# A change to a kernel

A Trainium2 kernel in raw Bass. Each change is traced through the code before it is run; then its result is given, and at the end why.

## The inputs

From the reference program:

~~~python
D_MODEL = 1024
BATCH = 1
SEQ = 512
DEPTH = 1
CHUNK = 64
HEAD_DIM = 64
N_HEADS_SB = 8
N_HEADS_CA = 8
D_SB = N_HEADS_SB * HEAD_DIM
D_CA = N_HEADS_CA * HEAD_DIM
D_MIX = D_SB + D_CA
QUERY_BLOCK = 128
LEFT_CHUNKS = 8
BAND = (LEFT_CHUNKS + 1) * CHUNK
REL_CLIP = 128
N_GROUPS = 4
EXPERTS_PER_GROUP = 8
TOP_K = 2
D_EXPERT = 256
LN_EPS = 1e-5
DEEPNORM_ALPHA = (2.0 * DEPTH) ** 0.25
DEEPNORM_BETA = (8.0 * DEPTH) ** -0.25
kernel_name = "hybrid_stickbreak_chunkrel_hmoe_deepnorm"
_drawn_inputs = setup_inputs
def setup_inputs(seed: int = 0) -> dict:
    key = jax.random.key(seed)
    ks = jax.random.split(key, 16)
    f32 = jnp.float32
    d = D_MODEL
    x = jax.random.normal(ks[0], (BATCH, SEQ, d), f32)
    w_in = jax.random.normal(ks[1], (DEPTH, d, 3 * D_SB + 3 * D_CA), f32) * d ** -0.5
    col_scale = jnp.concatenate([
        jnp.ones((2 * D_SB,), f32), jnp.full((D_SB,), DEEPNORM_BETA, f32),
        jnp.ones((2 * D_CA,), f32), jnp.full((D_CA,), DEEPNORM_BETA, f32)])
    w_in = w_in * col_scale
    w_out = jax.random.normal(ks[2], (DEPTH, D_MIX, d), f32) * D_MIX ** -0.5 * DEEPNORM_BETA
    rel_bias = jax.random.normal(ks[3], (DEPTH, N_HEADS_CA, 2 * REL_CLIP + 1), f32) * 0.1
    ln1_g = 1.0 + 0.01 * jax.random.normal(ks[4], (DEPTH, d), f32)
    ln1_b = 0.01 * jax.random.normal(ks[5], (DEPTH, d), f32)
    w_group = jax.random.normal(ks[6], (DEPTH, d, N_GROUPS), f32) * d ** -0.5
    b_group = 0.01 * jax.random.normal(ks[7], (DEPTH, N_GROUPS), f32)
    w_expert = jax.random.normal(ks[8], (DEPTH, N_GROUPS, d, EXPERTS_PER_GROUP), f32) * d ** -0.5
    b_expert = 0.01 * jax.random.normal(ks[9], (DEPTH, N_GROUPS, EXPERTS_PER_GROUP), f32)
    eshape = (DEPTH, N_GROUPS, EXPERTS_PER_GROUP)
    w_gate = jax.random.normal(ks[10], eshape + (d, D_EXPERT), f32) * d ** -0.5
    w_up = jax.random.normal(ks[11], eshape + (d, D_EXPERT), f32) * d ** -0.5 * DEEPNORM_BETA
    w_down = jax.random.normal(ks[12], eshape + (D_EXPERT, d), f32) * D_EXPERT ** -0.5 * DEEPNORM_BETA
    ln2_g = 1.0 + 0.01 * jax.random.normal(ks[13], (DEPTH, d), f32)
    ln2_b = 0.01 * jax.random.normal(ks[14], (DEPTH, d), f32)
    return {"x": x, "w_in": w_in, "w_out": w_out, "rel_bias": rel_bias,
            "ln1_g": ln1_g, "ln1_b": ln1_b, "w_group": w_group, "b_group": b_group,
            "w_expert": w_expert, "b_expert": b_expert, "w_gate": w_gate, "w_up": w_up,
            "w_down": w_down, "ln2_g": ln2_g, "ln2_b": ln2_b}
def setup_inputs(seed=0):
    import zlib
    import numpy as np
    out = dict(_drawn_inputs(seed))
    spreads = {}
    factors = {'rel_bias': 8.0,
     'ln1_g': 4.53,
     'ln1_b': 4.153,
     'b_group': 8.0,
     'b_expert': 8.0,
     'ln2_g': 5.481,
     'ln2_b': 5.744}
    for name, (base, spread) in spreads.items():
        noise = np.random.default_rng([zlib.crc32(name.encode()), seed]).standard_normal(out[name].shape)
        drawn = base * np.exp(spread * noise) if base else spread * noise
        out[name] = __import__('jax').numpy.asarray(drawn.astype(out[name].dtype))
    for name, factor in factors.items():
        out[name] = (out[name] * factor).astype(out[name].dtype)
    return out
~~~

## The kernel

This version passes the check below. Parts that the changes do not touch are left out, as marked.

~~~python
from contextlib import ExitStack
import concourse.bass as bass
from concourse import mybir
F32 = mybir.dt.float32
F32R = mybir.dt.float32r
BF16 = mybir.dt.bfloat16
I32 = mybir.dt.int32
ALU = mybir.AluOpType
ACT = mybir.ActivationFunctionType
AX = mybir.AxisListType
P = 128
NEG = -1e30
# ... lines 13 to 16 left out
def build(nc, x, w_in, w_out, rel_bias, ln1_g, ln1_b, w_group, b_group, w_expert, b_expert,
          w_gate, w_up, w_down, ln2_g, ln2_b, out):
    DEPTH, D, _ = w_in.shape
    S = x.shape[1]
    T = S // P
    KD = D // P
# ... lines 23 to 26 left out
    HEADS_CA = rel_bias.shape[1]
    REL = rel_bias.shape[2]
    CLIP = REL // 2
    G = w_group.shape[2]
    EG = w_expert.shape[3]
    E = G * EG
    F = w_gate.shape[4]
    FB = F // P
    ALPHA = (2.0 * DEPTH) ** 0.25
    SCALE = DH ** -0.5
    SLOTS = 64
# ... lines 38 to 53 left out
    with ExitStack() as ctx:
        base = (nc.sbuf_base + 63) // 64 * 64
        top = [base]
        def at(name, shape, dt, offset):
            return nc.alloc_sbuf_tensor_at(name, shape, dt, offset=offset)
# ... lines 59 to 62 left out
            return (n + 31) // 32 * 32
        def sb(name, shape, dt=F32):
            t = at(name, shape, dt, top[0])
            top[0] += size(shape, dt)
            return t
        def sem(name):
            return ctx.enter_context(nc.semaphore(name))
        hx = sb("hx", [P, T, D])
        gain_off = top[0]
        gain = sb("gain", [P, D])
# ... lines 73 to 78 stand in the diff
        nmean = sb("nmean", [P, 2 * T])
        row_sq = sb("row_sq", [P, 2 * T])
        std = sb("std", [P, 2 * T])
        rstd = sb("rstd", [P, 2 * T])
# ... lines 83 to 88 stand in the diff
        idx_get = sb("idx_get", [SLOTS, XES], I32)
        idx_put = sb("idx_put", [SLOTS, 2], I32)
        iota_i = sb("iota_i", [P, SLOTS], I32)
        iota_f = sb("iota_f", [P, SLOTS])
        iota_big = sb("iota_big", [P, EG])
        before = sb("before", [P, P], BF16)
        ones = sb("ones", [P, P], BF16)
        ids_i = sb("ids_i", [P, 2, T, 2], I32)
        ids_f = sb("ids_f", [P, 2, T, 2])
        ids_at = sb("ids_at", [P, 2 * T, 2, E])
        logit = sb("logit", [P, T, G + E])
        gmax = sb("gmax", [P, T])
        gdif = sb("gdif", [P, T, G])
        gexp = sb("gexp", [P, T, G])
# ... lines 103 to 107 left out
        gone = sb("gone", [P, T, G])
        picked = sb("picked", [P, T, G, EG])
# ... lines 110 to 121 left out
        ranked = at("ranked", [P, 2, T, E], F32, y_rows_off)
# ... lines 123 to 130 left out
        arena = (top[0] + 63) // 64 * 64
        top[0] = arena
# ... lines 133 to 135 left out
        bias = sb("bias", [P, HEADS_CA, S])
        turned = at("turned", [P, HEADS_CA, NEAR], F32, top[0])
# ... lines 138 to 147 left out
        mask_off = top[0]
# ... lines 149 to 151 left out
        arena_end = top[0] = max(top[0], arena + RING * SLOT + XES * D * 4 + 5 * 1024)
        at_rank = at("at_rank", [P, 2 * T, SLOTS], F32, y_rows_off + 1024)
        line = at("line", [HEADS_CA, LINE], F32, mask_off)
        rb = at("rb", [HEADS_CA, REL], F32, mask_off + 4096)
        assert top[0] <= nc.sbuf_usable_end, (top[0], nc.sbuf_usable_end)
        gate_w, up_w, down_w = [], [], []
        for r in range(RING):
            o = arena + r * SLOT
            gate_w.append(at(f"gate_w{r}", [P, KD, F], F32, o))
            up_w.append(at(f"up_w{r}", [P, KD, F], F32, o + KD * F * 4))
            down_w.append(at(f"down_w{r}", [P, FB, D], F32, o + 2 * KD * F * 4))
        last_slot = arena + (RING - 1) * SLOT
        gain2 = at("gain2", [P, D], F32, last_slot)
        shift2 = at("shift2", [P, D], F32, last_slot + D * 4)
        xe_off = arena + RING * SLOT
        xe = at("xe", [SLOTS, XES, D], F32, xe_off)
        top[0] = xe_off + XES * D * 4
        silu_g = sb("silu_g", [P, 2, F])
        hid = sb("hid", [SLOTS, 2, F])
        hidT = sb("hidT", [P, 2, FB, SLOTS])
        assert top[0] <= nc.sbuf_usable_end
        hT = at("hT", [P, KD, S], F32, arena_end - KD * S * 4)
        first_y = at("first_y", [P, T, D], F32, arena)
        second_y = at("second_y", [P, T, D], F32, arena + T * D * 4)
        bank = ctx.enter_context(nc.psum_tensor("bank", [P, 8, 512], F32))
        SC = bank[:, 0:2, :]
        TR = [bank[:, 2, :], bank[:, 3, :]]
        PQ, PK = bank[:, 4, :], bank[:, 5, :]
        PV = bank[:, 6, :]
        YT = bank[:, 7, :]
        XE = bank[:, 6, :].rearrange("p (c s) -> p c s", c=KD)
        GATE = [bank[0:SLOTS, 4 + i, 0:F] for i in range(2)]
        UP = [bank[SLOTS:2 * SLOTS, 4 + i, 0:F] for i in range(2)]
        HT = [bank[:, 2 + i, 0:FB * SLOTS].rearrange("p (b s) -> p b s", b=FB) for i in range(2)]
        DN = [[bank[j * SLOTS:(j + 1) * SLOTS, i, :] for j in range(2)] for i in range(2)]
# ... lines 187 to 197 left out
        s_sc = sem("s_sc")
        s_z = sem("s_z")
        s_fail = sem("s_fail"); s_masked = sem("s_masked"); s_scan = sem("s_scan"); s_one = sem("s_one")
        s_p = sem("s_p")
        s_mx = sem("s_mx"); s_nmx = sem("s_nmx"); s_inv = sem("s_inv")
        s_tr = [sem("s_tr0"), sem("s_tr1")]
        s_wT = [sem("s_wT0"), sem("s_wT1")]
        s_pv = [sem("s_pv0"), sem("s_pv1")]
        s_y = sem("s_y"); s_yt = sem("s_yt"); s_yTh = sem("s_yTh"); s_yTl = sem("s_yTl")
        s_mix = sem("s_mix")
# ... lines 208 to 213 stand in the diff
        s_onehot = sem("s_onehot"); s_rank = sem("s_rank"); s_passes = sem("s_passes")
        s_slots = sem("s_slots"); s_empty = sem("s_empty"); s_lower = sem("s_lower"); s_slotted = sem("s_slotted"); s_idx = sem("s_idx")
        s_xe0 = sem("s_xe0")
        s_gate_w = [sem(f"s_gate_w{r}") for r in range(RING)]
        s_up_w = [sem(f"s_up_w{r}") for r in range(RING)]
        s_down_w = [sem(f"s_down_w{r}") for r in range(RING)]
        s_gidx = sem("s_gidx"); s_pidx = sem("s_pidx")
        s_get = [sem(f"s_get{a}") for a in range(XES)]
        s_xeT = sem("s_xeT"); s_xeTs = sem("s_xeTs")
        s_gu = sem("s_gu"); s_silu = sem("s_silu"); s_prod = sem("s_prod")
# ... lines 224 to 227 left out
        s_scaled = sem("s_scaled")
# ... lines 229 to 249 left out
        def _(sp):
            for t in range(T):
                sp.dma_start(hx[:, t, :], x_v[:, t, :]).then_inc(s_x[t], 16)
# ... lines 253 to 258 left out
                src = bass.AP(w_in_v.tensor, w_in_v[:, n, 2 * D_SB:2 * D_SB + 1].offset,
                              [[3 * D, P], [3 * D_SB, 2], [1, D_SB]])
                sp.dma_start(raw[:, n % 2, :].rearrange("p (g j) -> p g j", g=2), src).then_inc(s_raw[n % 2], 16)
            for first_col, first_pair, pairs in ((0, 0, PAIRS_SB), (3 * D_SB, PAIRS_SB, PAIRS - PAIRS_SB)):
                with sp.Fori(0, pairs) as i:
                    for j in range(2):
                        chunk_free(FIRST_QK + 2 * first_pair + j + 2 * i)
                        sp.nop(nofuse=True)
                        src = w_in_v[:, :, ds(first_col + (1 - j) * D_SB + P * i, P)]
                        sp.dma_start(raw[:, j, :].rearrange("p (c m) -> p c m", c=KD), src).then_inc(s_raw[j], 16)
# ... lines 269 to 274 stand in the diff
                        sp.dma_start(w_route[:, :, 0:G], w_group[0].rearrange("(p c) g -> p c g", p=P)
                                     ).then_inc(s_rw, 16)
                        for g in range(G):
                            sp.dma_start(w_route[:, :, G + g * EG:G + (g + 1) * EG],
                                         w_expert[0, g].rearrange("(p c) e -> p c e", p=P)).then_inc(s_rw, 16)
            def expert_matrix(r, e, which):
                one = slice(e, e + 1) if isinstance(e, int) else ds(e, 1)
                if which == 0:
                    sp.dma_start(gate_w[r][:, :, :].rearrange("p c f -> p (c f)"),
                                 w_gate_v[:, one, :].rearrange("p e n -> p (e n)")).then_inc(s_gate_w[r], 16)
# ... lines 285 to 307 left out
            for t in range(T):
                sp.wait_ge(s_h, t + 1)
                sp.dma_start(h_v[:, t, :], hx[:, t, :]).then_inc(s_hst, 16)
# ... lines 311 to 331 left out
            sp.dma_start(gain2[:, :], everywhere(ln2_g[0], D)).then_inc(s_vec2, 16)
            sp.dma_start(shift2[:, :], everywhere(ln2_b[0], D)).then_inc(s_vec2, 16)
            sp.wait_ge(s_passes, 1)
            n_passes = sp.value_load(passes_i[0:1, 0:1], min_val=0, max_val=S // SLOTS)
# ... lines 336 to 347 left out
            for t in range(T):
                if t < T - 1:
                    sp.wait_ge(s_h, T + t + 1)
                else:
                    sp.wait_ge(s_last, 1)
                sp.dma_start(out_v[:, t, :], hx[:, t, :]).then_inc(s_out, 16)
            sp.wait_ge(s_out, 16 * T)
        @block.gpsimd
        def _(pool):
            pool.dma_start(rb[:, :], rel_bias[0]).then_inc(s_rb, 16)
            pool.memset(ident[:, :], 0.0).then_inc(s_ident, 1)
            pool.wait_ge(s_ident, 1)
            pool.affine_select(out=ident[:, :], in_=ident[:, :], compare_op=ALU.not_equal, fill=1.0, base=0,
# ... lines 361 to 366 stand in the diff
            pool.memset(eps[:, :], LN_EPS).then_inc(s_const, 1)
            pool.wait_ge(s_const, 5)
            pool.affine_select(out=before[:, :], in_=ones[:, :], compare_op=ALU.is_gt, fill=0.0, base=0,
                               pattern=[[1, P]], channel_multiplier=-1).then_inc(s_const, 1)
            pool.wait_ge(s_line, 2)
            pool.dma_start(line_dram, line[:, :]).then_inc(s_line_out, 16)
            pool.wait_ge(s_line_out, 16)
            pool.dma_start(turned[:, :, :], bass.AP(line_dram.tensor, 0, [[1, P], [LINE, HEADS_CA], [1, NEAR]])
                           ).then_inc(s_bias, 16)
# ... lines 376 to 386 left out
                    own = buf[:, b % 2, :, S - P:S]
                    pool.affine_select(out=own, in_=own, compare_op=ALU.is_gt, fill=none, base=0,
                                       pattern=[[0, 2], [-1, P]], channel_multiplier=1).then_inc(s_masked, 1)
            with pool.Fori(0, PAIRS_SB) as i:
                strictly_before(i, 0)
                strictly_before(i, 1)
                low_part(FIRST_QK + 4 + 2 * i, 0)
                strictly_before(i, 2)
                strictly_before(i, 3)
# ... lines 396 to 408 stand in the diff
            pool.wait_ge(s_idx, 1)
            pool.wait_ge(s_xe0, 1)
            def get(a, n, e):
                nc.gpsimd.tensor_copy(idx_get[:, a:a + 1], idx_all[:, 0, ds(e, 1)]).then_inc(s_gidx, 1)
                pool.wait_ge(s_gidx, n + 1)
                pool.nop(nofuse=True)
                pool.indirect_dma_start(
                    out=xe[:, a, :], out_offset=None, in_=h_dram,
                    in_offset=bass.IndirectOffsetOnAxis(ap=idx_get[:, a:a + 1], axis=0), bounds_check=S - 1,
                    oob_is_err=False).then_inc(s_get[a], 16)
            def put(q, n, e):
# ... lines 420 to 424 left out
                pool.indirect_dma_start(
                    out=y_dram, out_offset=bass.IndirectOffsetOnAxis(ap=idx_put[:, q:q + 1], axis=0),
                    in_=y_rows[0:SLOTS, q, :], in_offset=None, bounds_check=2 * S - 1,
# ... lines 428 to 452 left out
            n_passes = pool.value_load(passes_i[0:1, 0:1], min_val=0, max_val=S // SLOTS)
# ... lines 454 to 456 left out
                    pool.nop(nofuse=True)
                    with pool.Fori(0, E) as e:
                        n = E * ps + e
                        get(0, n, e)
                        put(0, n, e)
                        pool.wait_ge(s_put[0], 16 * n + (16 - 8 * E))
                        pool.nop(nofuse=True)
            with pool.Else():
                pool.nop(nofuse=True)
# ... lines 466 to 472 stand in the diff
            act.sem_inc(s_scan, CREDIT_SCAN)
            for h in range(2):
                act.sem_inc(s_tr[h], CREDIT_TR)
                act.sem_inc(s_wT[h], CREDIT_WT)
                act.sem_inc(s_pv[h], CREDIT_PV)
            act.sem_inc(s_y, 1)
            act.sem_inc(s_z, CREDIT_Z)
            act.sem_inc(s_yt, 1)
            act.sem_inc(s_yTl, 1)
            def high_part(n, slot, use, used=None):
# ... lines 483 to 486 left out
                nc.scalar.activation(w_hi[:, slot, :], raw[:, slot, :], ACT.Copy).then_inc(s_hi, 1)
            def turned_x(c):
                act.wait_ge(s_xT, c + 1)
                nc.scalar.activation(xT_hi[:, c, :], bank[:, c, :], ACT.Copy).then_inc(s_xTh, 1)
# ... lines 491 to 501 left out
            for b in (4, 0, 2, 6):
                nc.scalar.activation(values[:, b % 4, (b // 4) * D_SB:(b // 4 + 1) * D_SB], bank[:, b, :],
                                     ACT.Copy).then_inc(s_vout_a, 1)
                if b == 4:
                    high_part(FIRST_QK + 1, 1, FIRST_QK // 2, (s_vused, CHUNKS_V))
            def k_high(i):
# ... lines 508 to 510 left out
                for h in range(2):
                    for half in range(2):
                        ins = nc.scalar.activation(k_hi[half * DH:(half + 1) * DH, h, :],
                                                   PK[h * DH:(h + 1) * DH, :], ACT.Copy)
                    ins.then_inc(s_khi, 1)
            def q_high(i):
                act.wait_ge(s_pq, i + 1)
                for h in range(2):
                    own = slice(h * DH, (h + 1) * DH)
                    ins = nc.scalar.activation(q_both[own, h, :], PQ[own, :], ACT.Copy, scale=SCALE)
# ... lines 521 to 525 left out
            def weights_out(i, o, h=0):
# ... lines 527 to 529 left out
                nc.scalar.activation(wT[:, h, 0:W[b]], TR[h][:, 0:W[b]], ACT.Copy).then_inc(s_wT[h], 1)
            def stick_factors(i, o):
# ... lines 532 to 535 left out
                nc.scalar.activation(fail[:, b % 2, :, S - W[b]:S], SC[:, :, 0:W[b]], ACT.Sigmoid, scale=-1.0
# ... lines 537 to 539 left out
            def soft_weights(i, o):
                b, u = ORDER[o], unit(i, o)
                act.wait_ge(s_nmx, u - UNITS * PAIRS_SB + 1)
                for h in range(2):
                    z = Z[:, b % 2, h, 0:W[b]]
                    ins = nc.scalar.activation(z, z, ACT.Exp, bias=nnear[:, b % 2, h:h + 1],
# ... lines 546 to 582 left out
            nc.scalar.preload_act_table_set("exp_and_others")
            pair(PAIRS_SB, SOFT, STICK)
            with act.Fori(PAIRS_SB + 1, PAIRS - 1) as i:
                pair(i, SOFT, SOFT)
            pair(PAIRS - 1, SOFT, SOFT)
            weights_out(PAIRS - 1, 2)
            soft_weights(PAIRS - 1, 3)
            weights_out(PAIRS - 1, 3)
            for n in range(FIRST_OUT + 2, CHUNKS):
                high_part(n, n % 2, n // 2, (s_oused, n - 1 - FIRST_OUT))
# ... lines 593 to 604 stand in the diff
                nc.scalar.activation(std[:, n:n + 1], row_sq[:, n:n + 1], ACT.Sqrt, bias=eps[:, 0:1], scale=1.0 / D
                                     ).then_inc(s_sqrt, 1)
            def centre_and_root(first):
                for n in range(first, first + T):
                    centre(n)
                    root(n)
            centre_and_root(0)
            for t in range(T):
                act.wait_ge(s_hT, t + 1)
                nc.scalar.activation(hT[:, 0:KD // 2, t * P:(t + 1) * P],
                                     bank[:, 2 * t, :].rearrange("p (c s) -> p c s", c=KD // 2), ACT.Copy
                                     ).then_inc(s_hTe_act, 1)
            act.wait_ge(s_route, 3)
# ... lines 618 to 627 stand in the diff
                    act.wait_ge(s_prod, n - 1)
                nc.scalar.activation(silu_g[SLOTS:2 * SLOTS, q, :], GATE[q], ACT.Silu).then_inc(s_silu, 1)
            def first_half_out(q, n, put_uses):
                act.wait_ge(s_dn, n + 1)
                if not isinstance(n, int) or n >= 2:
                    act.wait_ge(s_put[q], 16 * put_uses)
                nc.scalar.activation(y_rows[0:SLOTS, q, 0:D // 2], DN[q][0], ACT.Copy).then_inc(s_ya, 1)
            def step(n, q, put_uses, more=True):
# ... lines 636 to 642 stand in the diff
            with act.Fori(1, EXPERT_ROUNDS) as rd:
                for r in range(RING):
                    step(rd * RING + r, r % 2, rd * (RING // 2) + r // 2)
            for n in range(RING * EXPERT_ROUNDS, E):
                step(n, n % 2, n // 2, more=n + 1 < E)
            act.wait_ge(s_passes, 1)
            n_passes = act.value_load(passes_i[0:1, 0:1], min_val=0, max_val=S // SLOTS)
            with act.If(n_passes > 1):
                with act.Fori(1, n_passes) as ps:
                    with act.Fori(0, E) as e:
# ... lines 653 to 659 left out
        def _(dve):
# ... lines 661 to 664 left out
            for c in range(KD):
                dve.wait_ge(s_xTh, c + 1)
                nc.vector.tensor_tensor(xT_lo[:, c, :], bank[:, c, :], xT_hi[:, c, :].bitcast(F32),
                                        ALU.subtract).then_inc(s_xTl, 1)
            dve.wait_ge(s_bias, 16)
            nc.vector.tensor_copy(bias[:, :, S - NEAR:], turned[:, :, ::-1]).then_inc(s_bmask, 1)
            nc.vector.tensor_copy(bias[:, :, 0:S - NEAR],
# ... lines 672 to 674 left out
            nc.vector.memset(bias[0:P // 2, :, S - P // 2:], NEG).then_inc(s_bmask, 1)
# ... lines 676 to 678 left out
            nc.vector.tensor_scalar(iota_big[:, :], iota_f[:, 0:EG], BIG, None, ALU.add).then_inc(s_bmask, 1)
# ... lines 680 to 682 left out
            for b in (5, 1, 3, 7):
                nc.vector.tensor_copy(values[:, b % 4, (b // 4) * D_SB:(b // 4 + 1) * D_SB], bank[:, b, :]
                                      ).then_inc(s_vout_d, 1)
            def q_out(i):
                dve.wait_ge(s_qhi, i + 1)
                for h in range(2):
                    own, other = slice(h * DH, (h + 1) * DH), slice((1 - h) * DH, (2 - h) * DH)
                    ins = nc.vector.scalar_tensor_tensor(out=q_both[other, h, :], in0=PQ[own, :], scalar=SCALE,
                                                         in1=q_both[own, h, :].bitcast(F32), op0=ALU.mult,
# ... lines 692 to 710 left out
            def stick_weights(i, o):
# ... lines 712 to 714 left out
                for h in range(2):
                    f = fail[:, b % 2, h, keys][:, ::-1]
                    ins = nc.vector.tensor_tensor_scan(f, f, f, 1.0, ALU.mult, ALU.min)
# ... lines 718 to 721 left out
                nc.vector.tensor_tensor(z, z, fail[:, b % 2, :, S - W[b] + 1:S + 1], ALU.mult).then_inc(s_p, 1)
            def y_out(i, kind):
# ... lines 724 to 728 left out
                else:
                    dve.wait_ge(s_inv, unit(i + 1, 0) - first_u)
                    nc.vector.tensor_tensor(y_pair[:, :, :].rearrange("p t (h d) -> p t h d", h=2),
                                            PV.rearrange("p (t h d) -> p t h d", t=T, h=2),
                                            pinv[:, :, :].unsqueeze(3).broadcast_to([P, T, 2, DH]),
                                            ALU.mult).then_inc(s_y, 1)
            def pair_out(i):
                dve.wait_ge(s_yt, i + 2)
                nc.vector.tensor_scalar(yT_hi[:, ds(i, 1), :].rearrange("p c s -> p (c s)"), YT, 1.0, None,
                                        ALU.mult).then_inc(s_yTh, 1)
# ... lines 739 to 744 left out
            def biased(i, o):
# ... lines 746 to 748 left out
                heads = bias[:, ds(2 * i - 2 * PAIRS_SB, 2), S - W[b]:]
                nc.vector.tensor_tensor(Z[:, b % 2, :, 0:W[b]], SC[:, :, 0:W[b]], heads, ALU.add).then_inc(s_z, 1)
            def maximum(i, o):
                b, u = ORDER[o], unit(i, o)
                dve.wait_ge(s_z, u + 1 + CREDIT_Z)
                nc.vector.tensor_reduce(near[:, b % 2, :], Z[:, b % 2, :, 0:W[b]], AX.X, ALU.max).then_inc(s_mx, 1)
                dve.wait_ge(s_mx, u - first_u + 1)
                nc.vector.tensor_scalar(nnear[:, b % 2, :], near[:, b % 2, :], -1.0, None, ALU.mult
                                        ).then_inc(s_nmx, 1)
            def inverse(i, o):
# ... lines 759 to 762 left out
                nc.vector.reciprocal(pinv[:, b, :], psumd[:, b % 2, :]).then_inc(s_inv, 1)
# ... lines 764 to 810 left out
            with dve.Fori(PAIRS_SB + 1, PAIRS - 1) as i:
                pair(i, SOFT, SOFT)
            pair(PAIRS - 1, SOFT, SOFT)
            weights_out(PAIRS - 1, 2)
            inverse(PAIRS - 1, 3)
            weights_out(PAIRS - 1, 3)
            y_out(PAIRS - 1, SOFT)
            pair_out(PAIRS - 1)
            def mean(n):
# ... lines 820 to 833 stand in the diff
                                               in1=bank[:, 2 * t:2 * t + 2, :].rearrange("p b n -> p (b n)"),
                                               op0=ALU.mult, op1=ALU.add, accum_out=row_sum[:, t:t + 1]
# ... lines 836 to 850 stand in the diff
            def then(ins):
                steps[0] += 1
                ins.then_inc(s_route, 1)
                dve.wait_ge(s_route, steps[0])
            def across(a, n):
                return a.unsqueeze(2).broadcast_to([P, T, n])
            def iota(n):
                return iota_f[:, 0:n].unsqueeze(1).broadcast_to([P, T, n])
            def first_max(values_, best, index, n):
                then(nc.vector.tensor_tensor(same[:, :, 0:n], values_, across(best, n), ALU.is_equal))
                then(nc.vector.scalar_tensor_tensor(
# ... lines 862 to 869 stand in the diff
            glog = logit[:, :, 0:G]
            then(nc.vector.tensor_reduce(gmax[:, :], glog, AX.X, ALU.max))
            then(nc.vector.tensor_tensor(gdif[:, :, :], glog, across(gmax[:, :], G), ALU.subtract))
            first_max(glog, gmax[:, :], gidx[:, :], G)
            then(nc.vector.tensor_tensor(gone[:, :, :], iota(G), across(gidx[:, :], G), ALU.is_equal))
            then(nc.vector.tensor_tensor(picked[:, :, :, :],
                                         logit[:, :, G:].rearrange("p t (g e) -> p t g e", g=G),
                                         gone[:, :, :].unsqueeze(3).broadcast_to([P, T, G, EG]), ALU.mult))
            then(nc.vector.tensor_reduce(elog[:, :, :], picked[:, :, :, :].rearrange("p t g e -> p t e g"),
                                         AX.X, ALU.add))
            then(nc.vector.tensor_reduce(emax[:, 0, :], elog[:, :, :], AX.X, ALU.max))
            first_max(elog[:, :, :], emax[:, 0, :], eidx[:, 0, :], EG)
            then(nc.vector.tensor_tensor(eone[:, :, :], iota(EG), across(eidx[:, 0, :], EG), ALU.is_equal))
            then(nc.vector.scalar_tensor_tensor(out=elog[:, :, :], in0=eone[:, :, :], scalar=NEG, in1=elog[:, :, :],
                                                op0=ALU.mult, op1=ALU.add))
            then(nc.vector.tensor_reduce(emax[:, 1, :], elog[:, :, :], AX.X, ALU.max))
            first_max(elog[:, :, :], emax[:, 1, :], eidx[:, 1, :], EG)
            nc.vector.tensor_tensor(edif[:, :], emax[:, 1, :], emax[:, 0, :], ALU.subtract).then_inc(s_eexp, 1)
            then(nc.vector.scalar_tensor_tensor(
                out=expert[:, :, :], in0=gidx[:, :].unsqueeze(1).broadcast_to([P, 2, T]), scalar=float(EG),
                in1=eidx[:, :, :], op0=ALU.mult, op1=ALU.add))
# ... lines 891 to 893 left out
            nc.vector.tensor_tensor(chosen_b[:, :, :], chosen[:, 0, :, :], chosen[:, 1, :, :], ALU.add
                                    ).then_inc(s_onehot, 1)
            then(nc.vector.tensor_tensor(
                ids_at[:, :, :, :],
                chosen[:, :, :, :].rearrange("p k t e -> p (k t) e").unsqueeze(2).broadcast_to([P, 2 * T, 2, E]),
                ids_f[:, :, :, :].rearrange("p k t c -> p (k t) c").unsqueeze(3).broadcast_to([P, 2 * T, 2, E]),
                ALU.mult))
            dve.wait_ge(s_rank, 1)
            RK = bank[:, 1, 0:T * E].rearrange("p (t e) -> p t e", t=T)
            for k in range(2):
                ins = nc.vector.tensor_tensor(ranked[:, k, :, :], chosen[:, k, :, :], RK, ALU.mult)
            then(ins)
            then(nc.vector.tensor_reduce(rank[:, :, :], ranked[:, :, :, :], AX.X, ALU.add))
            def fill_slots(ps):
                nc.vector.tensor_tensor(
                    at_rank[:, :, :], iota_f[:, :].unsqueeze(1).broadcast_to([P, 2 * T, SLOTS]),
                    rank[:, :, :].rearrange("p k t -> p (k t)").unsqueeze(2).broadcast_to([P, 2 * T, SLOTS]),
                    ALU.is_equal).then_inc(s_slots, 1)
                dve.wait_ge(s_slotted, ps + 1)
                found = bank[0:SLOTS, 7, 0:2 * E].rearrange("p (c e) -> p c e", c=2)
                nc.vector.tensor_scalar(empty[:, :, :], found, 0.0, float(FAR), ALU.is_equal, ALU.mult
                                        ).then_inc(s_empty, 1)
                dve.wait_ge(s_empty, ps + 1)
                nc.vector.scalar_tensor_tensor(out=idx_all[:, :, :], in0=found, scalar=-1.0, in1=empty[:, :, :],
                                               op0=ALU.add, op1=ALU.add).then_inc(s_idx, 1)
            fill_slots(0)
            then(nc.vector.tensor_reduce(count_f[:, :], bank[:, 2, 0:E], AX.X, ALU.max))
            then(nc.vector.tensor_scalar(count_i[:, :], count_f[:, :], float(SLOTS - 1), None, ALU.add))
            nc.vector.tensor_single_scalar(passes_i[:, :], count_i[:, :], SLOTS.bit_length() - 1,
                                           ALU.logical_shift_right).then_inc(s_passes, 1)
            dve.wait_ge(s_gexp, 1)
            then(nc.vector.tensor_reduce(gsum[:, :], gexp[:, :, :], AX.X, ALU.add))
            then(nc.vector.reciprocal(gprob[:, :], gsum[:, :]))
            dve.wait_ge(s_eexp, 2)
            then(nc.vector.tensor_scalar(esum[:, :], eexp[:, :], 1.0, None, ALU.add))
            then(nc.vector.reciprocal(einv[:, :], esum[:, :]))
            then(nc.vector.tensor_tensor(gate[:, 0, :], einv[:, :], gprob[:, :], ALU.mult))
            then(nc.vector.tensor_tensor(gate[:, 1, :], eexp[:, :], gate[:, 0, :], ALU.mult))
# ... lines 932 to 938 stand in the diff
            def product(q, n):
                dve.wait_ge(s_silu, n + 1)
                if not isinstance(n, int) or n >= 2:
                    dve.wait_ge(s_hidT, n - 1)
                nc.vector.tensor_tensor(hid[:, q, :], silu_g[SLOTS:2 * SLOTS, q, :], UP[q], ALU.mult
                                        ).then_inc(s_prod, 1)
            def turned_out(q, n):
                dve.wait_ge(s_hidT, n + 1)
                if not isinstance(n, int) or n >= 2:
                    dve.wait_ge(s_dn, n - 1)
                nc.vector.tensor_copy(hidT[:, q, :, :], HT[q]).then_inc(s_hid, 1)
            def second_half_out(q, n, put_uses):
# ... lines 951 to 953 left out
                nc.vector.tensor_copy(y_rows[0:SLOTS, q, D // 2:], DN[q][1]).then_inc(s_yd, 1)
            def expert_step(n, q, put_uses, left=2):
                if left >= 2:
                    step(q, n + 2)
                if left >= 1:
                    product(1 - q, n + 1)
                second_half_out(q, n, put_uses)
                if left >= 1:
                    turned_out(1 - q, n + 1)
            step(0, 0)
# ... lines 964 to 971 stand in the diff
            for n in range(RING * EXPERT_ROUNDS, E):
                expert_step(n, n % 2, n // 2, left=E - 1 - n)
            n_passes = dve.value_load(passes_i[0:1, 0:1], min_val=0, max_val=S // SLOTS)
            with dve.If(n_passes > 1):
                with dve.Fori(1, n_passes) as ps:
                    dve.wait_ge(s_put[0], 16 * E * ps + (-8 * E))
                    dve.wait_ge(s_put[1], 16 * (E // 2))
                    nc.vector.tensor_scalar(rank[:, :, :], rank[:, :, :], float(-SLOTS), None, ALU.add
                                            ).then_inc(s_lower, 1)
                    dve.wait_ge(s_lower, ps)
                    fill_slots(ps)
                    with dve.Fori(0, E) as e:
                        n = E * ps + e
                        step(0, n)
                        product(0, n)
                        turned_out(0, n)
                        second_half_out(0, n, n + (-E // 2))
            with dve.Else():
# ... lines 990 to 995 stand in the diff
                                               in1=hx[:, t, :], op0=ALU.mult, op1=ALU.add).then_inc(s_res1, 1)
            add_first(0)
            for t in range(T):
                n = T + t
                dve.wait_ge(s_res1, t + 1)
                nc.vector.scalar_tensor_tensor(out=hx[:, t, :], in0=second_y[:, t, :], scalar=gate[:, 1, t:t + 1],
                                               in1=hx[:, t, :], op0=ALU.mult, op1=ALU.add,
                                               accum_out=row_sum[:, n:n + 1]).then_inc(s_res, 1)
                mean(n)
# ... lines 1005 to 1013 stand in the diff
            pe.wait_ge(s_ident, 2)
            for c in range(KD):
                for t in range(T):
                    if c == 0:
                        pe.wait_ge(s_x[t], 16)
                    mm = nc.tensor.transpose(bank[:, c, t * P:(t + 1) * P], hx[:, t, c * P:(c + 1) * P], ident[:, :])
                mm.then_inc(s_xT, 1)
            def split_products(dst, a_hi, a_lo, b_hi, b_lo, start, stop):
                nc.tensor.matmul(dst, a_hi, b_hi, start=start, stop=False)
                nc.tensor.matmul(dst, a_lo, b_hi, start=False, stop=False)
                return nc.tensor.matmul(dst, a_hi, b_lo, start=False, stop=stop)
            for c in range(KD):
                pe.wait_ge(s_lo, c + 1)
                for g in range(2):
                    for t in range(T):
# ... lines 1029 to 1032 left out
                        mm = split_products(bank[:, 4 * g + t, :], xT_hi[:, c, a], xT_lo[:, c, a],
# ... lines 1034 to 1101 left out
            def out_products(t, c):
                for j in range(2):
                    a = slice(t * P, (t + 1) * P)
                    n = slice(j * 512, (j + 1) * 512)
                    mm = split_products(bank[:, 2 * t + j, :], yT_hi[:, c, a], yT_lo[:, c, a],
# ... lines 1107 to 1169 left out
                if c < KD - 1:
                    mm.then_inc(s_oused, 1)
            def turn_h(t):
                pe.wait_ge(s_h, t + 1)
                for c in range(KD):
                    mm = nc.tensor.transpose(bank[:, 2 * t + c // 4, c % 4 * P:(c % 4 + 1) * P], hx[:, t, c::KD],
                                             ident[:, :])
                mm.then_inc(s_hT, 1)
            def route(t):
                pe.wait_ge(s_hTe_act, t + 1)
# ... lines 1180 to 1190 stand in the diff
            pe.wait_ge(s_const, 6)
            for t in range(T):
                for j in range(t + 1):
                    nc.tensor.matmul(bank[:, 1, t * E:(t + 1) * E], before[:, :] if j == t else ones[:, :],
                                     chosen_b[:, j, :], start=(j == 0), stop=(j == t))
            for t in range(T):
                mm = nc.tensor.matmul(bank[:, 2, 0:E], ones[:, :], chosen_b[:, t, :], start=(t == 0),
                                      stop=(t == T - 1))
            mm.then_inc(s_rank, 1)
            def slots(ps):
                pe.wait_ge(s_slots, ps + 1)
                for j in range(2 * T):
                    mm = nc.tensor.matmul(bank[0:SLOTS, 7, 0:2 * E], at_rank[:, j, :],
# ... lines 1204 to 1207 left out
            def turn_x(a, n, use):
                pe.wait_ge(s_get[a], 16 * use + 16)
                if not isinstance(n, int) or n > 0:
                    pe.wait_ge(s_xeTs, n)
                    pe.nop(nofuse=True)
                for c in range(KD):
                    mm = nc.tensor.transpose(XE[:, c, :], xe[:, a, c::KD], ident[0:SLOTS, 0:SLOTS])
                mm.then_inc(s_xeT, 1)
            def gate_up(q, n, r, use):
                pe.wait_ge(s_gate_w[r], 16 * use + 16)
                pe.wait_ge(s_up_w[r], 16 * use + 16)
                pe.wait_ge(s_xeTs, n + 1)
                if not isinstance(n, int) or n >= 2:
                    pe.wait_ge(s_prod, n - 1)
                for c in range(KD):
                    nc.tensor.matmul(GATE[q], xeT[:, q, c, :], gate_w[r][:, c, :], start=(c == 0), stop=(c == KD - 1))
                    mm = nc.tensor.matmul(UP[q], xeT[:, q, c, :], up_w[r][:, c, :], start=(c == 0),
                                          stop=(c == KD - 1))
                mm.then_inc(s_gu, 1)
            def turn_hidden(q, n):
# ... lines 1228 to 1231 left out
                for b in range(FB):
                    mm = nc.tensor.transpose(HT[q][:, b, :], hid[:, q, b * P:(b + 1) * P], ident[0:SLOTS, 0:SLOTS])
# ... lines 1234 to 1265 left out
            n_passes = pe.value_load(passes_i[0:1, 0:1], min_val=0, max_val=S // SLOTS)
# ... lines 1267 to 1277 left out
_INS = ["x", "w_in", "w_out", "rel_bias", "ln1_g", "ln1_b", "w_group", "b_group", "w_expert", "b_expert",
# ... lines 1279 to 1292 left out
~~~

## The check

Each version is built for the chip and then run in the instruction-level simulator with its race detector on. The run must end, and the outputs must be finite and agree with the reference within bounds. A version can fail by a data race, a semaphore race, a deadlock, NaN or inf, wrong values, a read of memory that it has not written, or a refusal by the build. The simulator fills memory that was never written with NaN and refuses most reads of bytes that still belong to an earlier tile. The race detector takes semaphore waits and drains, with what follows from them, as order. Queue order serves between TensorE's matmuls and transposes, except in the row-tile case below; on another engine it does not order a compute instruction's write after an earlier compute instruction's read, whatever the distance. It also counts as data races, when nothing orders them, two engines on one PSUM bank and 32-partition quadrant, reads included; two matmuls from different row tiles of one tiling mode into one bank and quadrant; and two Pool instructions in which different Q7 cores both read or both write the same 16 partitions, the cores being counted from each operand's start partition. A wait on an engine's compute instruction covers its earlier compute instructions. Most reads of SBUF or PSUM bytes last written under another tensor's name are refused, padding included.

## Change 1, to the kernel above

~~~diff
--- before.py
+++ after.py
@@ -73,6 +73,10 @@
         shift = sb("shift", [P, D])
         w_route = sb("w_route", [P, KD, G + E])
         b_route = sb("b_route", [P, G + E])
+        w_gained = sb("w_gained", [P, KD, G + E])
+        shift_dot = sb("shift_dot", [P, G + E])
+        gain_T = sb("gain_T", [P, KD])
+        shift_T = sb("shift_T", [P, KD])
         ident = sb("ident", [P, P])
         eps = sb("eps", [P, 1])
         row_sum = sb("row_sum", [P, 2 * T])
@@ -83,6 +87,8 @@
         y_rows_off = top[0]
         y_rows = sb("y_rows", [P, 2, D])
         squares = at("squares", [P, 2, D], F32, y_rows_off)
+        shifted_w = at("shifted_w", [P, KD, G + E], F32, top[0])
+        ones_f = at("ones_f", [P, P], F32, top[0] + 2048)
         xeT = sb("xeT", [P, 2, KD, SLOTS])
         idx_all = sb("idx_all", [SLOTS, 2, E], I32)
         empty = sb("empty", [SLOTS, 2, E])
@@ -208,6 +214,7 @@
         s_vec = sem("s_vec"); s_vec2 = sem("s_vec2")
         s_res = sem("s_res"); s_mean = sem("s_mean"); s_centred = sem("s_centred"); s_sq = sem("s_sq")
         s_sqrt = sem("s_sqrt"); s_rstd = sem("s_rstd"); s_gain = sem("s_gain"); s_h = sem("s_h")
+        s_gained = sem("s_gained"); s_dot = sem("s_dot"); s_broute = sem("s_broute"); s_xg = sem("s_xg"); s_norm2 = sem("s_norm2"); s_alpha = sem("s_alpha")
         s_hst = sem("s_hst"); s_hT = sem("s_hT"); s_hTe_act = sem("s_hTe_act"); s_hTe_dve = sem("s_hTe_dve"); s_logit = sem("s_logit")
         s_rw = sem("s_rw"); s_last = sem("s_last")
         s_route = sem("s_route"); s_gexp = sem("s_gexp"); s_eexp = sem("s_eexp")
@@ -269,6 +276,8 @@
                 if first_pair == 0:
                     sp.dma_start(gain[:, :], everywhere(ln1_g[0], D)).then_inc(s_vec, 16)
                     sp.dma_start(shift[:, :], everywhere(ln1_b[0], D)).then_inc(s_vec, 16)
+                    sp.dma_start(gain_T[:, :], ln1_g[0].rearrange("(p c) -> p c", p=P)).then_inc(s_rw, 16)
+                    sp.dma_start(shift_T[:, :], ln1_b[0].rearrange("(p c) -> p c", p=P)).then_inc(s_rw, 16)
                     sp.dma_start(b_route[:, 0:G], everywhere(b_group[0], G)).then_inc(s_rw, 16)
                     sp.dma_start(b_route[:, G:], everywhere(b_expert[0], E)).then_inc(s_rw, 16)
                     with nc.allow_non_contiguous_dma(reason="router weights, once, short rows"):
@@ -361,6 +370,7 @@
                                pattern=[[-1, P]], channel_multiplier=1).then_inc(s_ident, 1)
             pool.memset(fail[:, :, :, S:], 1.0).then_inc(s_one, 1)
             pool.memset(ones[:, :], 1.0).then_inc(s_const, 1)
+            pool.memset(ones_f[:, :], 1.0).then_inc(s_dot, 1)
             pool.iota(iota_i[:, :], pattern=[[1, SLOTS]], base=0, channel_multiplier=0).then_inc(s_const, 1)
             pool.iota(ids_i[:, :, :, 0], pattern=[[0, 2], [P, T]], base=1, channel_multiplier=1).then_inc(s_const, 1)
             pool.iota(ids_i[:, :, :, 1], pattern=[[S, 2], [P, T]], base=1, channel_multiplier=1).then_inc(s_const, 1)
@@ -396,13 +406,6 @@
                 low_part(FIRST_QK + 5 + 2 * i, 1)
             for n in range(FIRST_QK + 4 + 2 * PAIRS_SB, CHUNKS):
                 low_part(n, n % 2)
-            def shifted(n, vector=shift):
-                t = n % T
-                pool.wait_ge(s_gain, n + 1)
-                nc.gpsimd.tensor_tensor(hx[:, t, :], hx[:, t, :], vector[:, :], ALU.add).then_inc(s_h, 1)
-            pool.wait_ge(s_vec, 32)
-            for n in range(T):
-                shifted(n)
             pool.wait_ge(s_logit, T)
             pool.memset(xe[:, :, :], 0.0).then_inc(s_xe0, 1)
             pool.wait_ge(s_hst, 16 * T)
@@ -466,7 +469,9 @@
             pool.sem_inc(s_all, 1)
             pool.wait_ge(s_vec2, 32)
             for n in range(T, 2 * T - 1):
-                shifted(n, shift2)
+                t = n % T
+                pool.wait_ge(s_gain, t + 1)
+                nc.gpsimd.tensor_tensor(hx[:, t, :], hx[:, t, :], shift2[:, :], ALU.add).then_inc(s_h, 1)
         @block.scalar
         def _(act):
             nc.scalar.preload_act_table_set("sigmoid_and_others")
@@ -593,12 +598,9 @@
             def centre(n):
                 t = n % T
                 act.wait_ge(s_mean, n + 1)
-                nc.scalar.activation(hx[:, t, :], hx[:, t, :], ACT.Identity, bias=nmean[:, n:n + 1]
-                                     ).then_inc(s_centred, 1)
-                act.wait_ge(s_centred, n + 1)
                 if n % T >= 2:
                     act.wait_ge(s_sq, n - 1)
-                nc.scalar.activation(squares[:, t % 2, :], hx[:, t, :], ACT.Square,
+                nc.scalar.activation(squares[:, t % 2, :], hx[:, t, :], ACT.Square, bias=nmean[:, n:n + 1],
                                      accum_out=row_sq[:, n:n + 1]).then_inc(s_sq, 1)
             def root(n):
                 act.wait_ge(s_sq, n + 1)
@@ -618,10 +620,6 @@
             nc.scalar.activation(gexp[:, :, :], gdif[:, :, :], ACT.Exp).then_inc(s_gexp, 1)
             act.wait_ge(s_eexp, 1)
             nc.scalar.activation(eexp[:, :], edif[:, :], ACT.Exp).then_inc(s_eexp, 1)
-            act.wait_ge(s_hst, 16 * T)
-            act.wait_ge(s_hT, T)
-            for t in range(T):
-                nc.scalar.activation(hx[:, t, :], hx[:, t, :], ACT.Copy, scale=ALPHA).then_inc(s_scaled, 1)
             def silu(q, n):
                 act.wait_ge(s_gu, n + 1)
                 if not isinstance(n, int) or n >= 2:
@@ -636,7 +634,6 @@
                 if more:
                     silu(1 - q, n + 1)
                 first_half_out(q, n, put_uses)
-            act.wait_ge(s_scaled, T)
             silu(0, 0)
             for n in range(RING):
                 step(n, n % 2, n // 2)
@@ -820,14 +817,24 @@
                 dve.wait_ge(s_res, n + 1)
                 nc.vector.tensor_scalar(nmean[:, n:n + 1], row_sum[:, n:n + 1], -1.0 / D, None, ALU.mult
                                         ).then_inc(s_mean, 1)
-            def scaled(n, vector=gain):
-                t = n % T
+            def reciprocal(n):
                 dve.wait_ge(s_sqrt, n + 1)
                 nc.vector.reciprocal(rstd[:, n:n + 1], std[:, n:n + 1]).then_inc(s_rstd, 1)
                 dve.wait_ge(s_rstd, n + 1)
-                nc.vector.scalar_tensor_tensor(out=hx[:, t, :], in0=hx[:, t, :], scalar=rstd[:, n:n + 1],
-                                               in1=vector[:, :], op0=ALU.mult, op1=ALU.mult).then_inc(s_gain, 1)
-            dve.wait_ge(s_vec, 32)
+            def normalised(t):
+                reciprocal(t)
+                nc.vector.tensor_scalar(hx[:, t, :], hx[:, t, :], nmean[:, t:t + 1], rstd[:, t:t + 1],
+                                        ALU.add, ALU.mult).then_inc(s_h, 1)
+            dve.wait_ge(s_rw, 16 * (5 + G))
+            nc.vector.tensor_tensor(w_gained[:, :, :], w_route[:, :, :],
+                                    gain_T[:, :].unsqueeze(2).broadcast_to([P, KD, G + E]), ALU.mult
+                                    ).then_inc(s_gained, 1)
+            nc.vector.tensor_tensor(shifted_w[:, :, :], w_route[:, :, :],
+                                    shift_T[:, :].unsqueeze(2).broadcast_to([P, KD, G + E]), ALU.mult
+                                    ).then_inc(s_gained, 1)
+            dve.wait_ge(s_gained, 2)
+            nc.vector.tensor_reduce(shift_dot[:, :], shifted_w[:, :, :].rearrange("p c n -> p n c"), AX.X, ALU.add
+                                    ).then_inc(s_gained, 1)
             for t in range(T):
                 dve.wait_ge(s_mix, t + 1)
                 nc.vector.scalar_tensor_tensor(out=hx[:, t, :], in0=hx[:, t, :], scalar=ALPHA,
@@ -836,15 +843,15 @@
                                                ).then_inc(s_res, 1)
                 mean(t)
                 if t >= 2:
-                    scaled(t - 2)
+                    normalised(t - 2)
             def half_hT(t):
                 dve.wait_ge(s_hT, t + 1)
                 nc.vector.tensor_copy(hT[:, KD // 2:, t * P:(t + 1) * P],
                                       bank[:, 2 * t + 1, :].rearrange("p (c s) -> p c s", c=KD // 2)
                                       ).then_inc(s_hTe_dve, 1)
-            scaled(T - 2)
+            normalised(T - 2)
             half_hT(0)
-            scaled(T - 1)
+            normalised(T - 1)
             for t in range(1, T):
                 half_hT(t)
             steps = [0]
@@ -862,8 +869,11 @@
                     out=cand[:, :, 0:n], in0=same[:, :, 0:n], scalar=-BIG,
                     in1=iota_big[:, 0:n].unsqueeze(1).broadcast_to([P, T, n]), op0=ALU.mult, op1=ALU.add))
                 then(nc.vector.tensor_reduce(index, cand[:, :, 0:n], AX.X, ALU.min))
+            dve.wait_ge(s_dot, 2)
+            nc.vector.tensor_tensor(b_route[:, :], b_route[:, :], bank[:, 0, T * (G + E):(T + 1) * (G + E)], ALU.add
+                                    ).then_inc(s_broute, 1)
+            dve.wait_ge(s_broute, 1)
             dve.wait_ge(s_logit, T)
-            dve.wait_ge(s_rw, 16 * (3 + G))
             LG = bank[:, 0, 0:T * (G + E)].rearrange("p (t n) -> p t n", t=T)
             then(nc.vector.tensor_tensor(logit[:, :, :], LG, b_route[:, :].unsqueeze(1).broadcast_to([P, T, G + E]),
                                          ALU.add))
@@ -932,7 +942,12 @@
             def step(q, n):
                 dve.wait_ge(s_xeT, n + 1)
                 wait_gu(n)
-                nc.vector.tensor_copy(xeT[:, q, :, :], XE).then_inc(s_xeTs, 1)
+                nc.vector.tensor_tensor(xeT[:, q, :, :], XE, gain_T[:, :].unsqueeze(2).broadcast_to([P, KD, SLOTS]),
+                                        ALU.mult).then_inc(s_xg, 1)
+                dve.wait_ge(s_xg, n + 1)
+                nc.vector.tensor_tensor(xeT[:, q, :, :], xeT[:, q, :, :],
+                                        shift_T[:, :].unsqueeze(2).broadcast_to([P, KD, SLOTS]), ALU.add
+                                        ).then_inc(s_xeTs, 1)
             def wait_gu(n):
                 if not isinstance(n, int) or n >= 2:
                     dve.wait_ge(s_gu, n - 1)
@@ -964,8 +979,19 @@
             step(1, 1)
             product(0, 0)
             turned_out(0, 0)
+            dve.wait_ge(s_vec, 32)
+            dve.wait_ge(s_hst, 16 * T)
+            dve.wait_ge(s_hT, T)
+            def scaled_rows(t):
+                nc.vector.scalar_tensor_tensor(out=hx[:, t, :], in0=hx[:, t, :], scalar=ALPHA, in1=gain[:, :],
+                                               op0=ALU.mult, op1=ALU.mult).then_inc(s_alpha, 1)
+                dve.wait_ge(s_alpha, t + 1)
+                nc.vector.scalar_tensor_tensor(out=hx[:, t, :], in0=shift[:, :], scalar=ALPHA, in1=hx[:, t, :],
+                                               op0=ALU.mult, op1=ALU.add).then_inc(s_scaled, 1)
             for n in range(RING):
                 expert_step(n, n % 2, n // 2)
+                if 1 <= n <= T:
+                    scaled_rows(n - 1)
             with dve.Fori(1, EXPERT_ROUNDS) as rd:
                 for r in range(RING):
                     expert_step(rd * RING + r, r % 2, rd * (RING // 2) + r // 2)
@@ -990,6 +1016,13 @@
                 dve.nop(nofuse=True)
             dve.wait_ge(s_scaled, T)
             dve.wait_ge(s_vec2, 32)
+            def gained(n):
+                t = n % T
+                reciprocal(n)
+                nc.vector.tensor_scalar(hx[:, t, :], hx[:, t, :], nmean[:, n:n + 1], rstd[:, n:n + 1],
+                                        ALU.add, ALU.mult).then_inc(s_norm2, 1)
+                dve.wait_ge(s_norm2, t + 1)
+                nc.vector.tensor_tensor(hx[:, t, :], hx[:, t, :], gain2[:, :], ALU.mult).then_inc(s_gain, 1)
             def add_first(t):
                 dve.wait_ge(s_first[t], 32)
                 nc.vector.scalar_tensor_tensor(out=hx[:, t, :], in0=first_y[:, t, :], scalar=gate[:, 0, t:t + 1],
@@ -1005,9 +1038,9 @@
                 if t + 1 < T:
                     add_first(t + 1)
                 if t >= 1:
-                    scaled(n - 1, gain2)
-            scaled(2 * T - 1, gain2)
-            dve.wait_ge(s_gain, 2 * T)
+                    gained(n - 1)
+            gained(2 * T - 1)
+            dve.wait_ge(s_gain, T)
             nc.vector.tensor_tensor(hx[:, T - 1, :], hx[:, T - 1, :], shift2[:, :], ALU.add).then_inc(s_last, 1)
         @block.tensor
         def _(pe):
@@ -1180,11 +1213,15 @@
                 pe.wait_ge(s_hTe_dve, t + 1)
                 for c in range(KD):
                     mm = nc.tensor.matmul(bank[:, 0, t * (G + E):(t + 1) * (G + E)], hT[:, c, t * P:(t + 1) * P],
-                                          w_route[:, c, :], start=(c == 0), stop=(c == KD - 1))
+                                          w_gained[:, c, :], start=(c == 0), stop=(c == KD - 1))
                 mm.then_inc(s_logit, 1)
-            pe.wait_ge(s_rw, 16 * (3 + G))
+            pe.wait_ge(s_gained, 3)
+            pe.wait_ge(s_dot, 1)
             for t in range(T):
                 turn_h(t)
+            pe.wait_ge(s_hTe_act, 1)
+            nc.tensor.matmul(bank[:, 0, T * (G + E):(T + 1) * (G + E)], ones_f[:, :], shift_dot[:, :], start=True,
+                             stop=True).then_inc(s_dot, 1)
             for t in range(T):
                 route(t)
             pe.wait_ge(s_onehot, 1)
~~~

### Trace

1. The hunks, in order.
- New SBUF tensors `w_gained` [128,8,36], `shift_dot` [128,36], `gain_T`, `shift_T` [128,8].
- `shifted_w` [128,8,36] and `ones_f` [128,128] alias the start of `xeT`, at offsets 0 and 2048.
- Six new semaphores.
- SP: two more DMAs on `s_rw`.
- Pool: memset of `ones_f`, increments `s_dot`.
- Pool: first-norm `shifted` loop and `s_vec` wait removed.
- Pool: second-norm shift inlined, waits `s_gain >= t + 1`.
- ACT `centre`: Identity write removed, Square takes `bias=nmean`.
- ACT: ALPHA scaling and its `s_hst`, `s_hT`, `s_scaled` waits removed.
- DVE: `reciprocal`, `normalised` (increments `s_h`), `w_gained`, `shifted_w`, `shift_dot`.
- DVE: `b_route` += bank 0 columns 144..179.
- DVE `step`: gain and shift applied to `xeT`, `s_xg`.
- DVE: `scaled_rows`, `gained`, `s_gain` wait T.
- PE: `route` uses `w_gained`; new matmul into bank 0.

Sizes: T=4, KD=8, G=4, E=32, G+E=36.

2. `s_rw` count. Before: 2 `b_route` DMAs, 1 `w_group`, 4 `w_expert` = 7 = 3+G. After: 9 = 5+G, so DVE waits for 144, the full count. PE drops its `s_rw` wait and waits `s_gained >= 3`, reached only by the reduce, which follows DVE's `s_rw` wait. The DVE wait removed before `LG` is covered by the earlier one. Shapes: `ln1_g[0]` as "(p c) -> p c" is [128,8], contiguous rows of 32 bytes.

3. Layout. `turn_h` transposes `hx[:, t, c::KD]`, so partition p of chunk c holds feature 8p+c. `w_route` uses "(p c) g -> p c g" and `gain_T[p, c]` is `ln1_g[8p+c]`. They agree. The logit is z·(g⊙w) + Σ b·w + b_route. `shift_dot[p, n]` sums `shifted_w` over c; the matmul with `ones_f` sums over p and repeats the result on all 128 partitions. `turn_x` uses `xe[:, a, c::KD]`, the same layout, so `XE * gain_T + shift_T` rebuilds h.

4. Aliases. `xeT` is 2·8·64·4 = 4096 bytes per partition. `shifted_w` takes bytes 0..1151, `ones_f` 2048..2559; disjoint and inside. Each is written under its own name before being read: `shifted_w` by DVE, read after `dve.wait_ge(s_gained, 2)`; `ones_f` by Pool, read after `pe.wait_ge(s_dot, 1)`. Is the first `xeT` write ordered after those reads? `step(0, 0)` writes bytes 0..2047. The reduce precedes DVE instructions that DVE itself waits on (`s_rstd`, `s_route`), and such a wait covers earlier instructions. `step(1, 1)` writes 2048..4095 after `dve.wait_ge(s_dot, 2)`. Both halves are fully written as `xeT` before `gate_up` reads them. Space grows by 1152+144+32+32 = 1360 bytes; the total cannot be formed.

5. `s_dot`. Pool gives 1, PE gives 2. PE's increment follows its own wait for 1, so that wait has one possible source. DVE's wait for 2 needs both.

6. Bank 0, the new matmul against earlier readers. `turn_h(0)` writes banks 0 and 1; ACT copies bank 0 for t=0 and increments `s_hTe_act`. `pe.wait_ge(s_hTe_act, 1)` stands before the new matmul. DVE's read of banks 0–1 in the residual for t=0 precedes `normalised(0)`, which `turn_h(0)` waits on through `s_h >= 1`. Columns 144..179 lie inside the bank. `start=True` clears bits only; each later `route(t)` starts its own group and leaves those columns' data alone. Operands are fp32 SBUF, as in `route`.

7. Bank 0, the new DVE read against `route`. PE order: new matmul (`s_dot` → 2), then `route(0)` to `route(3)`, each eight matmuls into `bank[:, 0, t*36:(t+1)*36]` on all 128 partitions: columns 0..35, 36..71, 72..107, 108..143. The waits of `route(t)`: `s_hTe_act >= t+1`, `s_hTe_dve >= t+1`. DVE order: `half_hT(0..3)` (`s_hTe_dve` → 4), then `dve.wait_ge(s_dot, 2)`, then the `tensor_tensor` reading `bank[:, 0, 144:180]`, then `dve.wait_ge(s_broute, 1)`, then `dve.wait_ge(s_logit, T)`.
- Is the read after the route writes? DVE has seen only `s_dot = 2`, which covers PE up to the new matmul. `s_hT` waits cover only the transposes. The `s_logit` wait comes after the read.
- Is it before them? `s_broute` is waited on only by DVE. `s_hTe_dve` increments come from instructions before the read. ACT's copies depend only on `s_hT`. `route` is printed in full and has no other wait.

The Trainium skill, page "PSUM — Partial Sum Buffer", states that two engines on one bank and quadrant collide even at disjoint columns. The check counts this as a race. A DVE read and 32 PE writes share bank 0, all four quadrants, with no order either way. This holds on every schedule; in time, `route(3)` becomes ready just as DVE finishes `half_hT(3)` and starts the read.

8. First norm. ACT Square reads `hx[t]` after `s_mean >= t+1`, which follows `s_res`. `normalised(t)` overwrites `hx[t]` after `s_sqrt >= t+1`; `root` follows `s_sq`, so the read is finished. Square computes (x + nmean)². `nmean` is ordered for DVE through `s_mean` → ACT → `s_sqrt`. Two fp32 pointer scalars share a dtype. `s_h` takes 1..4 from DVE, 5..7 from Pool; SP's waits for T+t+1 = 5, 6, 7 still match.

9. Removed waits. Pool loses `s_vec >= 32`; it no longer reads `shift`. DVE waits on it before `scaled_rows`. ACT loses `s_hst` and `s_hT`; DVE takes both before writing `hx`. ACT's `s_scaled` wait guarded its own removed writes. `pool.wait_ge(s_logit, T)` before the `xe` memset remains.

10. `scaled_rows(n-1)` for n = 1..4 needs RING ≥ 5; RING is defined in lines left out. With a smaller RING, `dve.wait_ge(s_scaled, T)` would never be met, later than step 7. The value is ALPHA·z·g + ALPHA·b, with `s_alpha >= t+1` between the two writes. Whether `gain` (`gain_off`) is aliased is also left out.

11. `step`. Calls run n = 0, 1, 2, …, 31, then 32·ps+e; `s_xg` reaches n+1 at each wait. `s_xeTs` comes from the second instruction, which covers the read of XE for `turn_x`. One PSUM input per instruction. Empty slots now hold `shift` in place of zero; the scatter drops them by `bounds_check`.

12. Second norm. `gained(4..7)` raises `s_norm2` and `s_gain` to 1..4. Pool waits 1, 2, 3 for t = 0, 1, 2; DVE waits 4 before the last add. The counts match.

13. Weighing. Values, counts and aliases close. The DVE read of `bank[:, 0, 144:180]` is unordered against the `route` matmuls in the same bank, on every schedule, and comes before the RING question of step 10. A build refusal for space cannot be excluded but has no printed support. The forecast is a data race by PSUM bank conflict on bank 0.

Verdict before the run: it fails with a data race (chance of passing: 4 in 100).

### Result

The version failed with a data race.

~~~text
PsumBankConflict: PSUM bank conflict (core 0): DVE READ(bank) and the earlier PE WRITE(bank) both use PSUM bank 0, partitions 0-31, and nothing orders them: the earlier instruction is PE instruction #1323 and engine DVE is only synchronized with PE instructions through #1313.
Prior Instruction I-4214 :  PE Matmult out=[dt.float32@bank_set+36:[[4096, 128], [1, 36]]] in=[dt.float32@w_gained_54_set+36:[[288, 128], [1, 36]], dt.float32@hT_158_set+640:[[4096, 128], [1, 128]]] start_tensor_calc=False stop_tensor_calc=False tile_size=(128, 128) tile_position=(0, 0) 
Current Instruction I-2349 : DVE TensorTensor wait:S[s_dot]>=2 out=[dt.float32@b_route_53_set:[[36, 128], [1, 36]]] in=[dt.float32@b_route_53_set:[[36, 128], [1, 36]], dt.float32@bank_set+144:[[4096, 128], [1, 36]]] op=AluOpType.add  update:S[s_broute]++1
~~~

## Trying a fix

Step 7 found this fault. The read at `bank_set+144` waits only for `s_dot` >= 2. PE's #1323 writes `bank_set+36`; `w_gained` +36 and `hT` +640 make it `route(1)`, c=1. The existing `s_logit` wait must precede the read.

~~~diff
--- before.py
+++ after.py
@@ -871,8 +871,8 @@
                 then(nc.vector.tensor_reduce(index, cand[:, :, 0:n], AX.X, ALU.min))
             dve.wait_ge(s_dot, 2)
+            dve.wait_ge(s_logit, T)
             nc.vector.tensor_tensor(b_route[:, :], b_route[:, :], bank[:, 0, T * (G + E):(T + 1) * (G + E)], ALU.add
                                     ).then_inc(s_broute, 1)
             dve.wait_ge(s_broute, 1)
-            dve.wait_ge(s_logit, T)
             LG = bank[:, 0, 0:T * (G + E)].rearrange("p (t n) -> p t n", t=T)
             then(nc.vector.tensor_tensor(logit[:, :, :], LG, b_route[:, :].unsqueeze(1).broadcast_to([P, T, G + E]),
~~~

`s_logit` reaches T only after all 32 `route` matmuls, and PE's later writes to bank 0 wait for `s_onehot`, after DVE's reads. No `route` wait depends on the moved read, so no cycle forms; counts and space stay. Columns 144..179 keep their data. Two left-out facts weigh against a pass: RING must be at least 5 for four `scaled_rows` calls, and `gain` must not be overwritten through an alias at `gain_off`. Chance of passing: 72 in 100.

The patched version passed the check.

The run confirms that moving `dve.wait_ge(s_logit, T)` ahead of the `b_route` add cures the fault; a chip was not tried. The change stays whole; only the overlap of that add with the `route` matmuls is given up. A `pe.wait_ge(s_broute, 1)` before the first `route` call would also order the pair, untested. The doubts about RING and `gain_off` rested on left-out lines, and the run met neither.

## Why change 1 failed

The rule comes from the check and the Trainium skill, page "PSUM — Partial Sum Buffer": two engines on one bank and quadrant collide even at disjoint columns. Before the change, DVE read bank 0 as `LG` only after `dve.wait_ge(s_logit, T)`, which covers every `route` matmul.

On a chip, an overlap in time raises `PSUM_COLLISION` and can give the reader wrong data, by that page; not run.

The trace in hindsight. Step 7 decided it, and its "`route` is printed in full" holds: the kernel prints the first wait and the diff context the rest. Its timing remark on `route(3)` names eight of the 32 writes that could collide; the detector reported one of the eight in `route(1)`.

Step 10 rested on left-out RING and `gain_off`; step 4 left the space total open. The patched version keeps `scaled_rows` and the new tensors and passes, which settles these doubts for the check. The trace named no second fault.

Step 4's growth of 1360 bytes is false: `sb` advances by `size(shape, dt)`, and the printed `return (n + 31) // 32 * 32` just above it rounds the 144 bytes of `shift_dot` up to 160, which makes 1376 for the four new `sb` tensors, before `arena` is rounded up to 64. Step 11's "in place of zero" is too broad: in the printed pass loop `get(0, n, e)` fills `xe[:, 0, :]` again with no new memset, so an empty slot there can keep a row of an earlier gather. Neither slip touches the verdict.

To carry over. When a change puts a new matmul result in spare columns of a PSUM bank and another engine reads it, check that read against every later matmul into the same bank and quadrant. A wait on the producing matmul alone does not order it, and disjoint columns give no protection.
